# A change to a kernel

A Trainium2 kernel in raw Bass. Each change is traced through the code before it is run; then its result is given, and at the end why.

## The inputs

From the reference program:

~~~python
D_MODEL = 1024
BATCH = 1
SEQ = 256
DEPTH = 1
PLE_DIM = 256
GDN_HEADS = 4
GDN_DK = 128
GDN_DV = 128
CONV_WIDTH = 4
MLSTM_HEADS = 4
MLSTM_DQK = 64
MLSTM_DV = 128
CHUNK = 64
D_FF = -(-(8 * D_MODEL) // (3 * 256)) * 256
GDN_QK = GDN_HEADS * GDN_DK
GDN_V = GDN_HEADS * GDN_DV
ML_QK = MLSTM_HEADS * MLSTM_DQK
ML_V = MLSTM_HEADS * MLSTM_DV
IN_SIZES = (GDN_QK, GDN_QK, GDN_V, GDN_V, GDN_HEADS, GDN_HEADS,
            ML_QK, ML_QK, ML_V, ML_V, MLSTM_HEADS, MLSTM_HEADS,
            D_MODEL, D_MODEL)
IN_WIDTH = 2 * GDN_QK + 2 * GDN_V + 2 * GDN_HEADS + 2 * ML_QK + 2 * ML_V + 2 * MLSTM_HEADS + 2 * D_MODEL
CONV_CH = 2 * GDN_QK + GDN_V
NORM_EPS = 1e-6
DEPTH_2 = 2
N_MIXERS = 2
D_RNN = 128 * round(4 * D_MODEL / (3 * 128))
LRU_BLOCKS = 16
LRU_BLOCK = D_RNN // LRU_BLOCKS
LRU_C = 8.0
FOX_HEADS = 16
FOX_HEAD_DIM = D_MODEL // FOX_HEADS
QUERY_BLOCK = 128
PEER_HEADS = 8
PEER_KEYS = 128
PEER_EXPERTS = PEER_KEYS * PEER_KEYS
PEER_TOPK = 16
def setup_inputs(seed=0):
    out = dict(first_inputs(seed))
    for name, value in second_inputs(seed + 1).items():
        if name != "x":
            out[name + "_2"] = value
    return out
def setup_inputs(seed=0):
    import zlib
    import numpy as np
    out = dict(_drawn_inputs(seed))
    spreads = {}
    factors = {'gdn_norm': 2.963,
     'ml_i_bias': 64.0,
     'ml_norm': 3.13,
     'g_ple': 5.319,
     'l0_mix_norm_g_2': 3.135,
     'l0_lru_conv_b_2': 2.8,
     'l0_lru_ra_b_2': 8.0,
     'l0_lru_ri_b_2': 8.0,
     'l0_ffn_norm_g_2': 3.676,
     'l0_ffn_mod_b_2': 4.596,
     'l1_mix_norm_g_2': 8.0,
     'l1_mix_mod_b_2': 7.51,
     'l1_fox_q_norm_g_2': 8.0,
     'l1_fox_k_norm_g_2': 8.0,
     'l1_ffn_norm_g_2': 4.329,
     'l1_ffn_mod_b_2': 5.663}
    for name, (base, spread) in spreads.items():
        noise = np.random.default_rng([zlib.crc32(name.encode()), seed]).standard_normal(out[name].shape)
        drawn = base * np.exp(spread * noise) if base else spread * noise
        out[name] = __import__('jax').numpy.asarray(drawn.astype(out[name].dtype))
    for name, factor in factors.items():
        out[name] = (out[name] * factor).astype(out[name].dtype)
    return out
~~~

## The kernel

This version passes the check below. Parts that the changes do not touch are left out, as marked.

~~~python
from contextlib import ExitStack
import numpy as np
import concourse.bass as bass
from concourse import mybir
F32 = mybir.dt.float32
F32R = mybir.dt.float32r
U32 = mybir.dt.uint32
ACT = mybir.ActivationFunctionType
ALU = mybir.AluOpType
AX = mybir.AxisListType
P = 128
T = 256
TT = T // P
D = 1024
KD = D // P
EPS = 1e-6
BIG = 1e30
LOWEST = -3e38
RAW = 4
# ... lines 20 to 25 stand in the diff
FF = 2816
FFG = FF // P
BLK = 88
NBLK = 16
FH = 16
FE = 64
PH = 8
TOPK = 16
KEYS = 128
LEVELS = 7
MODS = 4
STREAM = [
# ... lines 38 to 43 left out
    ("peer0_q", 16, 1024, P, True), ("peer0_keys", 2, 1024, P, False), ("peer0_experts", 2 * KEYS, 1024, P, True),
    ("fox_qk", 16, 1024, P, True), ("fox_v", 8, 1024, P, True), ("fox_og", 8, 1024, P, True),
    ("fox_out", 8, 1024, P, True),
    ("peer1_q", 16, 1024, P, True), ("peer1_keys", 2, 1024, P, False), ("peer1_experts", 2 * KEYS, 1024, P, True),
]
DOWN = (8, 8, 6)
TILE0 = {}
CUT0 = {}
# ... lines 52 to 54 left out
    TILE0[_name] = _n
    _n += _count
    if _cut:
        CUT0[_name] = _q
# ... lines 59 to 63 left out
    elif _name in ("mod", "ple", "peer0_keys", "peer1_keys"):
# ... lines 65 to 91 left out
class Steps:
    def __init__(self, eng, sem, own):
        self.eng, self.sem, self.own, self.count, self.last = eng, sem, own, {}, None
    def did(self, ins, name=None):
        if isinstance(name, tuple):
            self.last = name
        else:
            name = name or self.own
            self.count[name] = self.count.get(name, 0) + 1
            self.last = (name, self.count[name])
        ins.then_inc(self.sem(self.last[0]), 1)
    def settle(self):
        self.eng.wait_ge(self.sem(self.last[0]), self.last[1])
# ... lines 105 to 114 left out
def count_outs():
# ... lines 116 to 141 left out
    for layer in range(2):
        stage(f"norm{5 + 2 * layer}", 1)
        stage(f"peer{layer}_q", 16)
        stage(f"peer{layer}_scores", 8)
        stage(f"peer{layer}_turn", TT)
        stage(f"peer{layer}_place", T // 4)
        if layer == 0:
# ... lines 149 to 154 left out
            for kind, h in fox_order():
                if kind != "values":
# ... lines 157 to 159 left out
OUT0 = count_outs()
def lru_out_of(kind, j):
    base = OUT0["lru"]
    if kind in ("x", "g"):
        return base + (2 * j if j == 0 else 2 + 4 * (j - 1)) + (kind == "g")
    return base + (4 * j + 4 if j < NBLK - 1 else 4 * NBLK - 2) + (kind == "ri")
USED0, _n = {}, 0
for _name, _count in (("mv", 2), ("mod", 24 * MODS), ("ffn_down", 2 * KD), ("lru_out", KD), ("peer0_experts", KEYS),
                      ("fox_v", 4), ("peer1_experts", KEYS)):
# ... lines 169 to 179 stand in the diff
        return ("hidden_ready", KEYS * int(name[4]) + s + 1) if kind == "u" else ("tiles_used", USED0[name] + s + 1)
    if name == "mod":
        return "tiles_used", USED0[name] + i + 1
    if name in ("mv", "fox_v"):
        return ("tiles_used", USED0[name] + i // 2 + 1) if i % 2 == 0 else ("outs", OUT0[name] + i + 1)
    if name == "ffn_down":
        m, part_ = i // 3, i % 3
        return ("tiles_used", USED0[name] + 2 * m + part_ + 1) if part_ < 2 else ("outs", OUT0[name] + m + 1)
    if name == "lru_out":
        return ("tiles_used", USED0[name] + i // 2 + 1) if i % 2 == 0 else ("outs", OUT0[name] + i // 2 + 1)
    if name == "lru_in":
        return "outs", lru_out_of("xg"[i % 2], i // 2) + 1
    if name.endswith("keys"):
        return "outs", OUT0[name.replace("keys", "scores")] + 6 + 2 * i
    per_tile = {"branch_a": 2, "branch_b": 2, "ple": 4}.get(name, 1)
    return "outs", OUT0[name] + per_tile * (i + 1)
# ... lines 196 to 200 left out
TILES = [(name, i) for name, count, _, _, _ in STREAM for i in range(count)]
CUTS = [(name, i) for name, count, _, _, cut in STREAM if cut for i in range(count)]
def raw_free(n):
    name, i = TILES[n]
    return ("low_done", CUT0[name] + i + 1) if name in CUT0 else tile_used(name, i)
def cut_free(q):
    return tile_used(*CUTS[q])
def build(nc, streams, xT, pT, consts, vecs, small_w, fox_f_w, lru_gate_w, out):
    with ExitStack() as ctx:
        sem = Signals(nc, ctx)
        def sb(name, shape, dt=F32):
            return ctx.enter_context(nc.sbuf_tensor(name, shape, dt))
        ring = sb("ring", [P, RAW, SLOT])
        high = sb("high", [P, CUT, SLOT], F32R)
        low = sb("low", [P, CUT, SLOT], F32R)
        x = sb("x", [P, KD, T])
        hs = sb("hs", [P, 2, KD, T], F32R)
        wts = sb("wts", [P, 3, 2, T], F32R)
# ... lines 219 to 228 left out
        routeT = sb("routeT", [P, 3, T])
        tiny = sb("tiny", [P, 512])
        with nc.sbuf_tensor("work", [P, KEYS * T], F32) as work:
            pass
        parts_ = ctx.enter_context(nc.sbuf_tensor("parts", [P, 2 * FFG * T], F32R))
        mm = ctx.enter_context(nc.psum_tensor("mm", [P, BANKS, 512], F32))
        ms = ctx.enter_context(nc.psum_tensor("ms", [P, 4, 512], F32))
        def cst(name):
            a_, b_ = CONST0[name]
# ... lines 238 to 243 left out
        ident, upper, ones, heads64, iota = cst("ident"), cst("upper"), cst("ones"), cst("heads"), cst("iota")
        free = [0]
        def area(n, at=None):
            a = free[0] if at is None else at
            free[0] = a + n
            assert free[0] <= KEYS * T
            return work[:, a:a + n]
# ... lines 251 to 276 left out
        X = area(8 * P).rearrange("p (j t) -> p j t", j=8)
# ... lines 278 to 314 left out
        fo = area(KD * T).rearrange("p (j t) -> p j t", j=KD)
        fsq = area(2 * KD * T)
        fd = area(TT * FH * P).rearrange("p (j c t) -> p j c t", j=FH, c=TT)
        fL = area(3 * 384).rearrange("p (j t) -> p j t", j=3)
        fP = area(3 * 384).rearrange("p (j t) -> p j t", j=3)
        fPT = area(3 * 384).rearrange("p (j t) -> p j t", j=3)
# ... lines 321 to 327 stand in the diff
        cand2 = area(PH * 256).rearrange("p (j n) -> p j n", j=PH)
        hot = area(PH * 256)
        hot2 = area(PH * 256)
        top = area(2 * PH * 16).rearrange("p (s j k) -> p j s k", j=PH, s=2)
        topi_flat = area(2 * PH * 16).bitcast(U32)
        topi = topi_flat.rearrange("p (s j k) -> p j s k", j=PH, s=2)
        topf_flat = area(2 * PH * 16)
        topf = topf_flat.rearrange("p (s j k) -> p j s k", j=PH, s=2)
        best = area(PH * 16).rearrange("p (j k) -> p j k", j=PH)
# ... lines 337 to 344 stand in the diff
        placed = work[:, :].rearrange("p (e t) -> p e t", e=KEYS)
        mix = scratch[:, 0:3 * T].rearrange("p (j t) -> p j t", j=3)
        hf = scratch[:, :].rearrange("p (j t) -> p j t", j=KD)
        onehot = scratch[:, :].rearrange("p (b s i n) -> p b s i n", b=2, s=2, i=4)
        def col(a, n):
            return tiny[:, a:a + n]
# ... lines 351 to 383 left out
        def tile_ready(eng, n):
            eng.wait_ge(sem(f"slot{n % RAW}_loaded"), 16 * (n // RAW + 1))
        def out_ready(eng, n):
            eng.wait_ge(sem("outs"), n + 1)
        def out_taken(eng, n):
            eng.wait_ge(sem(f"bank{n % BANKS}_taken"), n // BANKS + 1)
        def taken(n):
            return f"bank{n % BANKS}_taken", n // BANKS + 1
        block = ctx.enter_context(nc.Block())
        @block.sync
        def _(sp_):
# ... lines 395 to 400 left out
            for name, count, width, parts__, cut in STREAM:
                base, src = TILE0[name], streams[name]
                def load(n, which):
                    w = which.shape[-1]
                    sp_.dma_start(ring[0:parts__, n % RAW, 0:w], which).then_inc(sem(f"slot{n % RAW}_loaded"), 16)
                def load_one(i):
                    if base + i >= RAW:
                        what, value = raw_free(base + i - RAW)
                        sp_.wait_ge(sem(what), value)
                    if name == "ffn_down":
                        m, a_ = i // 3, i % 3 * SLOT
# ... lines 412 to 420 left out
                what, value = raw_free(base)
                with sp_.Fori(1, count // RAW) as r:
                    for j in range(RAW):
                        sp_.wait_ge(sem(what), r * RAW + (value + j - RAW))
# ... lines 425 to 429 left out
        def _(pe):
# ... lines 431 to 436 left out
            def slot(n):
                tile_ready(pe, n)
                return ring[:, n % RAW, :]
            def parts_of(name, i, width=SLOT):
                q = CUT0[name] + i
                pe.wait_ge(sem("high_done"), q + 1)
                return q, high[:, q % CUT, 0:width], low[:, q % CUT, 0:width]
            def low_ready(q):
                pe.wait_ge(sem("low_done"), q + 1)
# ... lines 446 to 457 left out
            def group(dst, pairs, first=True):
                for i, (a, b) in enumerate(pairs):
                    ins = pe.matmul(dst, a, b, start=first and i == 0, stop=i == len(pairs) - 1,
                                    skip_group_check=True)
# ... lines 462 to 482 left out
            def dense_tokens(stage, pairs):
                for p_ in range(pairs):
                    for half in range(2):
# ... lines 486 to 495 left out
                        if half == 0:
                            ins_.then_inc(sem("tiles_used"), 1)
# ... lines 498 to 503 left out
            def mods(count):
                for _ in range(2 * count):
# ... lines 506 to 513 left out
                    group(mm[:, MOD_BANK, i:i + 1], [(w[:, k * P:(k + 1) * P], csilu[:, k:k + 1]) for k in range(KD)]) \
                        .then_inc(sem("tiles_used"), 1)
# ... lines 516 to 596 left out
            for i in range(4):
                ins = pe.matmul(mm[:, 0, i * P:(i + 1) * P], XT[:, 2 * i, :], vb[:, 2 * i, :], start=True, stop=True,
                                skip_group_check=True)
            S.did(ins, "vn0_ready")
            for i in range(4):
                ins = pe.matmul(mm[:, 1, i * P:(i + 1) * P], kbg[:, i, :], XT[:, 2 * i + 1, :], start=True, stop=True,
                                skip_group_check=True)
# ... lines 604 to 606 left out
            for i in range(4):
                ins = pe.matmul(mm[:, 2, i * P:(i + 1) * P], kdec[:, i, :], vn[0][:, i, :], start=True, stop=True,
                                skip_group_check=True)
# ... lines 610 to 619 left out
            for i in range(4):
                dst = ms[:, i // 2, (i % 2) * T:(i % 2) * T + P]
                pe.matmul(dst, vn[0][:, i, :], attnT[:, 2 * i, :], start=True, stop=True, skip_group_check=True)
                dst = ms[:, i // 2, (i % 2) * T + P:(i % 2) * T + 2 * P]
# ... lines 624 to 639 left out
            for i in range(4):
                a, o = i // 2, 64 * (i % 2)
                pe.matmul(ms[:, i, 0:P], mq[o:o + 64, a, 0:P], mk[o:o + 64, a, 0:P], start=True, stop=True,
                          skip_group_check=True)
                ins = pe.matmul(ms[:, i, P:3 * P], mq[o:o + 64, a, P:2 * P], mk[o:o + 64, a, :], start=True, stop=True,
                                skip_group_check=True)
# ... lines 646 to 658 left out
            for i in range(4):
                dst = ms[:, i // 2, (i % 2) * T:(i % 2 + 1) * T]
                pe.matmul(dst, mv[:, 0, i * P:(i + 1) * P], ST[:, i, 0:2 * P], start=i % 2 == 0, stop=False,
                          skip_group_check=True)
# ... lines 663 to 687 left out
            for m in range(KD):
                dst = bank(OUT0["ffn_down"] + m)[:, 0:T]
                k0 = 0
                for i, rows in enumerate(DOWN):
# ... lines 692 to 694 left out
                    S.did(ins, "outs") if i == len(DOWN) - 1 else ins.then_inc(sem("tiles_used"), 1)
# ... lines 696 to 714 left out
            for j in range(NBLK):
                for b, kind in enumerate(("x", "g")):
                    q, wh, wl = parts_of("lru_in", 2 * j + b)
                    ws = [(wh[:, k * BLK:(k + 1) * BLK], wl[:, k * BLK:(k + 1) * BLK]) for k in range(KD)]
                    S.did(three_passes(bank(lru_out_of(kind, j))[0:BLK, 0:T], q, ws, hgroups), "outs")
# ... lines 720 to 723 left out
            for m in range(KD):
                dst = bank(OUT0["lru_out"] + m)[:, 0:T]
                for half in range(2):
# ... lines 727 to 729 left out
                    ins = three_passes(dst, q, ws, acts, first=half == 0, last=half == 1)
                    S.did(ins, "outs") if half == 1 else ins.then_inc(sem("tiles_used"), 1)
            def experts(L):
                norm(5 + 2 * L, True)
                h_ready(5 + 2 * L)
                dense(f"peer{L}_q", 16)
                w = [slot(TILE0[f"peer{L}_keys"] + i) for i in range(2)]
                out_taken(pe, OUT0[f"peer{L}_q"] + 15)
                for c in range(TT):
                    for g in range(4):
                        n = OUT0[f"peer{L}_scores"] + 4 * c + g
                        dst = bank(n)
                        for j in range(4 * g, 4 * g + 4):
                            ins = pe.matmul(dst[:, (j % 4) * P:(j % 4 + 1) * P], eq[:, j, c * P:(c + 1) * P],
# ... lines 744 to 749 stand in the diff
                    for s in range(3):
                        ins = pe.transpose(dst[:, s * P:(s + 1) * P], route[:, c, s, :], ident)
                    S.did(ins, "outs")
# ... lines 753 to 759 stand in the diff
                    ins.then_inc(sem("outs"), 1)
                with pe.Fori(0, T // 16) as r:
                    for j in range(4):
# ... lines 763 to 805 stand in the diff
            n = OUT0["fox_small"]
            pe.wait_ge(sem("wfox_loaded"), 16)
            S.did(token_gates(bank(n), wfox), "outs")
            n += 1
            pe.wait_ge(sem("fox_logf"), 1)
            dst = bank(n)
            group(dst[:, 0:16], [(upper, ffs[:, 0, :])])
            ins = group(dst[:, 16:32], [(upper, ffs[:, 1, :]), (ones, ffs[:, 0, :])])
            S.did(ins, "outs")
# ... lines 815 to 817 left out
            for j in range(8):
                n = OUT0["fox_squares"] + j
                pe.wait_ge(sem("fox_sq"), j // 4 + 1)
                S.did(pe.matmul(bank(n), heads64, fsq[:, j * 512:(j + 1) * 512], start=True, stop=True), "outs")
            pe.wait_ge(sem("fox_diag"), 1)
            pe.wait_ge(sem("fox_normal"), 2)
            for kind, hd in fox_order():
                a, o = hd // 2, 64 * (hd % 2)
                if kind == "scores":
                    dst = bank(OUT0[f"fox_scores{hd}"])
                    group(dst[:, 0:P], [(fq3[o:o + 64, a, 0:P], fk3[o:o + 64, a, 0:P]), (ones, fd[:, hd, 0, :])])
                    ins = group(dst[:, P:3 * P], [(fq3[o:o + 64, a, P:2 * P], fk3[o:o + 64, a, :]),
                                                  (ones, fd[:, hd, :, :].rearrange("p c t -> p (c t)"))])
                    S.did(ins, "outs")
                elif kind == "turn":
                    dst = bank(OUT0[f"fox_turn{hd}"])
# ... lines 834 to 837 left out
                else:
# ... lines 839 to 841 left out
                    dst = ms[o:o + 64, a % 4, 0:T]
                    pe.matmul(dst, fv[:, 0, hd * FE:(hd + 1) * FE], fPT[:, hd % 3, 0:2 * P], start=True, stop=False,
                              skip_group_check=True)
# ... lines 845 to 850 left out
        def _(act):
# ... lines 852 to 874 left out
            def ahead(stage, t, more=CUT - 1):
                end = min(CUT0[stage] + t + more, RUN_END[stage])
                while cuts_made[0] <= end:
# ... lines 878 to 881 left out
                    if q >= CUT:
                        what, value = cut_free(q - CUT)
                        act.wait_ge(sem(what), value)
                    rows, width = tile_shape(name, i)
                    act.activation(high[0:rows, q % CUT, 0:width], ring[0:rows, n_ % RAW, 0:width], ACT.Copy) \
                        .then_inc(sem("high_done"), 1)
                    cuts_made[0] += 1
            def evacuate(n, dst, func=ACT.Copy, m=P, width=T):
                out_ready(act, n)
                src = mm[0:m, n % BANKS, 0:width]
                if len(dst.shape) == 3:
                    src = src.rearrange("p (j n) -> p j n", n=P)
# ... lines 894 to 992 left out
            def lru_act(j):
# ... lines 994 to 999 left out
                S.did(act.activation(li[0:BLK, j, :], mm[0:BLK, n % BANKS, 0:T], ACT.Sigmoid,
                                     bias=v("ri_b", j, j + 1, BLK)), taken(n))
                out_taken(act, lru_out_of("ra", j))
# ... lines 1003 to 1015 left out
            out_taken(act, lru_out_of("g", NBLK - 1))
            S.did(act.activation(lg[0:BLK], lg[0:BLK], ACT.Gelu), "lru_gelu")
            def experts(L):
                ahead(f"peer{L}_q", 0)
                squares(5 + 2 * L)
                root(5 + 2 * L)
                high_parts(5 + 2 * L)
                for j in range(16):
                    ahead(f"peer{L}_q", j)
                    evacuate(OUT0[f"peer{L}_q"] + j, eq[:, j, :])
                for c in range(TT):
# ... lines 1027 to 1035 stand in the diff
                n0 = OUT0[f"peer{L}_place"]
# ... lines 1037 to 1074 stand in the diff
            squares(6)
            root(6)
            high_parts(6)
            act.wait_ge(sem("fox_nz"), 1)
            S.did(act.activation(ffe, ffn_, ACT.Exp))
            S.settle()
            S.did(act.activation(ffl, ffe, ACT.Ln, bias=1.0), "fox_ln")
# ... lines 1082 to 1094 left out
            for i in range(FH + 2):
                if i < FH:
# ... lines 1097 to 1100 left out
                    act.activation(fP[:, b, 0:P], fL[:, b, 0:P], ACT.Exp, bias=fnm[:, b, 0:1],
                                   accum_out=fsum[:, b, 0:1])
                    S.did(act.activation(fP[:, b, P:3 * P], fL[:, b, P:3 * P], ACT.Exp, bias=fnm[:, b, 1:2],
# ... lines 1104 to 1110 left out
        @block.gpsimd
        def _(pool):
            def cut_low(rows, width, raw_slot, cut_slot):
                pool.tensor_tensor(low[0:rows, cut_slot, 0:width], ring[0:rows, raw_slot, 0:width],
                                   high[0:rows, cut_slot, 0:width].bitcast(F32), ALU.subtract) \
                    .then_inc(sem("low_done"), 1)
            def cut_one(name, i):
# ... lines 1118 to 1123 stand in the diff
                if not name.endswith("experts"):
                    for i in range(count):
# ... lines 1126 to 1137 stand in the diff
        def _(dve):
            S = Steps(dve, sem, "dve_step")
            def tt(out_, a, b, op, name=None):
                S.did(dve.tensor_tensor(out_, a, b, op), name)
            def ts(out_, a, s1, s2, op0, op1=None, name=None):
                S.did(dve.tensor_scalar(out_, a, s1, s2, op0, *([op1] if op1 is not None else [])), name)
            def stt(out_, a, s, b, op0, op1, name=None, **kw):
                S.did(dve.scalar_tensor_tensor(out=out_, in0=a, scalar=s, in1=b, op0=op0, op1=op1, **kw), name)
            def bank(n, m=P, width=T):
                out_ready(dve, n)
                return mm[0:m, n % BANKS, 0:width]
            def norm(i, gain):
                n = OUT0[f"norm{i}"]
                src = bank(n)
                if i >= 1:
                    S.settle()
                ts(rstd[:, :], src, 1.0 / D, EPS, ALU.mult, ALU.add, taken(n))
# ... lines 1155 to 1159 left out
                for k in range(KD):
                    dst, name = (x, "x_done" if k == KD - 1 else None) if i == 3 else (hf, "h_scaled")
                    stt(dst[:, k, :], x[:, k, :], gain[:, k:k + 1], rstd[:, :], ALU.mult, ALU.mult, name)
# ... lines 1163 to 1182 left out
            src = bank(n, width=32).rearrange("p (c j) -> p c j", c=TT)
# ... lines 1184 to 1345 left out
            dve.wait_ge(sem("tiles_used"), USED0["mod"] + 24 * MODS)
# ... lines 1347 to 1361 left out
            def residual(stage, gate=None):
                for j in range(KD):
                    n = OUT0[stage] + j
                    src = bank(n)
# ... lines 1366 to 1373 left out
            for j in range(FFG):
                out_taken(dve, OUT0["ffn_up"] + 2 * j)
                n = OUT0["ffn_up"] + 2 * j + 1
                src = bank(n)
# ... lines 1378 to 1381 left out
            for j in range(KD):
                n = OUT0["ple"] + j
                out_taken(dve, OUT0["ple_gate"] + j)
                src = bank(n)
# ... lines 1386 to 1427 left out
            out_taken(dve, lru_out_of("ri", NBLK - 1))
            S.settle()
            ts(lr[0:BLK], lt[0:BLK], 1.0, None, ALU.add)
# ... lines 1431 to 1435 left out
            ts(lc[0:BLK], lr[0:BLK], 2.0, -1.0, ALU.mult, ALU.add)
# ... lines 1437 to 1440 left out
            for j in range(NBLK):
                S.did(dve.tensor_tensor_scan(lr[0:BLK, j, :], lc[0:BLK, j, :], li[0:BLK, j, :], 0.0, ALU.mult, ALU.add))
# ... lines 1443 to 1445 left out
                tt(lt[0:BLK, j, :], lr[0:BLK, j, :], lg[0:BLK, j, :], ALU.mult)
                cut_parts(ys[0:BLK, 0, j, :], ys[0:BLK, 1, j, :], lt[0:BLK, j, :], "lru_y")
            residual("lru_out", mod[:, 16:24])
            def experts(L):
                i = 1 + 2 * L
                norm(5 + 2 * L, modg[:, 8 * i:8 * i + 8])
# ... lines 1452 to 1493 stand in the diff
                    stt(x[:, m, :], ms[:, m // 2, (m % 2) * T:(m % 2 + 1) * T], g, x[:, m, :], ALU.mult, ALU.add,
                        "x_done" if m == KD - 1 else None)
            def route_tile(L, c):
                for g in range(4):
                    out_taken(dve, OUT0[f"peer{L}_scores"] + 4 * c + g)
                if c or L:
                    S.settle()
                def best16(vals, idx, src, spare, count):
                    for rnd in range(2):
                        s = src if rnd == 0 else spare
                        lo, hi = 8 * rnd, 8 * rnd + 8
                        for j in range(count):
                            S.did(dve.max(vals(j)[:, lo:hi], s(j)))
                        S.settle()
                        for j in range(count):
                            S.did(dve.max_index(idx(j)[:, lo:hi], vals(j)[:, lo:hi], s(j)))
                        if rnd == 0:
                            for j in range(count):
                                S.did(dve.match_replace(spare(j), vals(j)[:, 0:8], src(j), LOWEST))
# ... lines 1513 to 1518 left out
                for j in range(PH):
                    tt(cand4[:, j], top[:, j, 0, :].unsqueeze(2).to_broadcast([P, 16, 16]),
                       top[:, j, 1, :].unsqueeze(1).to_broadcast([P, 16, 16]), ALU.add)
                S.settle()
                besti3 = besti.rearrange("p (j k) -> p j k", j=PH)
                best16(lambda j: best[:, j, :], lambda j: besti3[:, j, :],
# ... lines 1525 to 1533 stand in the diff
                for s in range(2):
                    hot3 = hot.rearrange("p (q a) -> p q a", a=16)
                    tt(hot3, partf[:, s, :].unsqueeze(2).to_broadcast([P, P, 16]),
                       iota[:, 0:16].unsqueeze(1).to_broadcast([P, P, 16]), ALU.is_equal)
                    S.settle()
                    hot4 = hot.rearrange("p (j k a) -> p j k a", j=PH, k=16)
                    prod = hot2.rearrange("p (j k a) -> p j k a", j=PH, k=16)
                    for j in range(PH):
                        tt(prod[:, j], hot4[:, j], topf[:, j, s, :].unsqueeze(1).to_broadcast([P, 16, 16]), ALU.mult)
# ... lines 1543 to 1554 stand in the diff
            n = OUT0["fox_small"]
            src = bank(n, width=32).rearrange("p (c j) -> p c j", c=TT)
            tt(ffz, src, v("fox_fb").unsqueeze(1).to_broadcast([P, TT, 16]), ALU.add, taken(n))
            S.settle()
            ts(ffs, ffz, -1.0, None, ALU.mult)
            S.settle()
# ... lines 1561 to 1564 left out
            tt(ffs, ffs, ffl, ALU.add)
# ... lines 1566 to 1568 left out
            S.did(dve.tensor_copy(fcum, bank(n, width=32).rearrange("p (c j) -> p c j", c=TT)), taken(n))
# ... lines 1570 to 1577 left out
            for s, f in enumerate((fq, fk)):
# ... lines 1579 to 1594 left out
            for i in range(FH + 4):
                if i < FH:
                    b = i % 3
                    n = OUT0[f"fox_scores{i}"]
                    src = bank(n, width=384)
# ... lines 1600 to 1645 left out
def kernel(**inputs):
# ... lines 1647 to 1678 left out
    for L in range(2):
        s[f"peer{L}_q"] = columns(a[f"l{L}_peer_q_w_2"])
        keys = np.stack([a[f"l{L}_peer_subkey1_2"], a[f"l{L}_peer_subkey2_2"]], 1)
# ... lines 1682 to 1738 left out
~~~

## The check

Each version is built for the chip and then run in the instruction-level simulator with its race detector on. The run must end, and the outputs must be finite and agree with the reference within bounds. A version can fail by a data race, a semaphore race, a deadlock, NaN or inf, wrong values, a read of memory that it has not written, or a refusal by the build. The simulator fills memory that was never written with NaN and refuses most reads of bytes that still belong to an earlier tile.

## Change 1, to the kernel above

~~~diff
--- before.py
+++ after.py
@@ -20,6 +20,7 @@
 CUT = 3
 SLOT = 1024
 UNROLL = 6
+EARLY = 36
 LAG = 2
 BANKS = 4
 GH = 4
@@ -169,11 +170,16 @@
     USED0[_name] = _n
     _n += _count
 def expert_tile(i):
+    if i < EARLY:
+        return "u", i
+    if i < 2 * EARLY:
+        return "v", i - EARLY
+    i -= 2 * EARLY
     if i < LAG:
-        return "u", i
-    if i >= 2 * KEYS - LAG:
-        return "v", i - KEYS
-    return ("u", LAG + (i - LAG) // 2) if (i - LAG) % 2 == 0 else ("v", (i - LAG) // 2)
+        return "u", EARLY + i
+    if i >= 2 * (KEYS - EARLY) - LAG:
+        return "v", EARLY + i - (KEYS - EARLY)
+    return ("u", EARLY + LAG + (i - LAG) // 2) if (i - LAG) % 2 == 0 else ("v", EARLY + (i - LAG) // 2)
 def tile_used(name, i):
     if name.endswith("experts"):
         kind, s = expert_tile(i)
@@ -321,7 +327,7 @@
         fy = area(2 * T).rearrange("p (j t) -> p j t", j=2)
         fq3 = fq.rearrange("p (j t) -> p j t", j=KD)
         fk3 = fk.rearrange("p (j t) -> p j t", j=KD)
-        eq = area(16 * T, 0).rearrange("p (j t) -> p j t", j=16)
+        eq = area(16 * T, EARLY * T).rearrange("p (j t) -> p j t", j=16)
         es = area(TT * 16 * KEYS).rearrange("p (c j n) -> p c j n", c=TT, j=16)
         es2 = area(16 * KEYS).rearrange("p (j n) -> p j n", j=16)
         cand = area(PH * 256).rearrange("p (j n) -> p j n", j=PH)
@@ -337,8 +343,8 @@
         besti = area(PH * 16).bitcast(U32)
         part = area(2 * PH * 16).bitcast(U32).rearrange("p (s k) -> p s k", s=2)
         partf = area(2 * PH * 16).rearrange("p (s k) -> p s k", s=2)
-        shifted = area(PH * 16).rearrange("p (j k) -> p j k", j=PH)
-        expo = area(PH * 16).rearrange("p (j k) -> p j k", j=PH)
+        shifted = area(TT * PH * 16).rearrange("p (c j k) -> p c j k", c=TT, j=PH)
+        expo = area(TT * PH * 16).rearrange("p (c j k) -> p c j k", c=TT, j=PH)
         sums = area(PH)
         rsums = area(PH)
         route = area(TT * 3 * P).rearrange("p (c s k) -> p c s k", c=TT, s=3)
@@ -744,6 +750,37 @@
                                             w[j // 8][:, (j % 8) * P:(j % 8 + 1) * P], start=True, stop=True,
                                             skip_group_check=True)
                         S.did(ins, "outs")
+                q0 = CUT0[f"peer{L}_experts"]
+                body = 2 * UNROLL
+                def products(dsts, i, r, acts_of, first):
+                    q = (q0 + i) % CUT
+                    pe.wait_ge(sem("high_done"), r * body + (q0 + i + 1))
+                    for s_, (a_, b_) in enumerate(((0, 0), (0, 1), (1, 0))):
+                        if s_ == 2:
+                            pe.wait_ge(sem("low_done"), r * body + (q0 + i + 1))
+                        w_ = (high, low)[a_][:, q, :]
+                        for k in range(KD):
+                            ins_ = pe.matmul(dsts[k], w_[:, k * P:(k + 1) * P], acts_of(b_, k),
+                                             start=first(k) and s_ == 0, stop=False, skip_group_check=True)
+                    return ins_
+                def hidden(s_, i, r, steps, first=False):
+                    if not first:
+                        pe.wait_ge(sem("hidden_taken"), r * steps + (KEYS * L + s_ - 3 + 1))
+                    products([mm[:, s_ % 3, 0:T]] * KD, i, r, lambda b_, k: hs[:, b_, k, :],
+                             lambda k: k == 0).then_inc(sem("hidden_ready"), 1)
+                def values(s_, i, r, steps, first=False):
+                    pe.wait_ge(sem("weighted"), r * steps + (KEYS * L + s_ + 1))
+                    products([ms[:, m // 2, (m % 2) * T:(m % 2 + 1) * T] for m in range(KD)], i, r,
+                             lambda b_, k: wts[:, s_ % 3, b_, :],
+                             lambda k: first and k % 2 == 0).then_inc(sem("tiles_used"), 1)
+                for j in range(4):
+                    out_taken(pe, OUT0[f"peer{L}_scores"] + 4 + j)
+                for j in range(body):
+                    hidden(j, j, 0, 0, first=j < 3)
+                with pe.Fori(1, EARLY // body) as r:
+                    for j in range(body):
+                        hidden(j, j, r, body)
+                pe.wait_ge(sem("hidden_taken"), KEYS * L + EARLY)
                 for c in range(TT):
                     dst = bank(OUT0[f"peer{L}_turn"] + c)
                     pe.wait_ge(sem("routed"), TT * L + c + 1)
@@ -753,7 +790,8 @@
                 n0 = OUT0[f"peer{L}_place"]
                 def place(n, wait_taken, wait_hot, b):
                     pe.wait_ge(sem(taken(n)[0]), wait_taken)
-                    pe.wait_ge(sem("onehots"), wait_hot)
+                    pe.wait_ge(sem("first_onehots"), wait_hot)
+                    pe.wait_ge(sem("second_onehots"), wait_hot)
                     for i in range(4):
                         ins = pe.matmul(mm[:, n % BANKS, i * P:(i + 1) * P], onehot[:, b, 0, i, :],
                                         onehot[:, b, 1, i, :], start=True, stop=True, skip_group_check=True)
@@ -763,43 +801,25 @@
                         place(n0 + j, r + (n0 + j) // BANKS, r * 4 + (T // 4 * L + j + 1), j % 2)
                 for j in range(4):
                     out_taken(pe, n0 + T // 4 - 4 + j)
-                q0 = CUT0[f"peer{L}_experts"]
-                def products(dsts, i, r, ws_of, acts_of, first):
-                    q = (q0 + i) % CUT
-                    pe.wait_ge(sem("high_done"), r * (2 * UNROLL) + (q0 + i + 1))
-                    for s_, (a_, b_) in enumerate(((0, 0), (0, 1), (1, 0))):
-                        if s_ == 2:
-                            pe.wait_ge(sem("low_done"), r * (2 * UNROLL) + (q0 + i + 1))
-                        w = (high, low)[a_][:, q, :]
-                        for k in range(KD):
-                            ins_ = pe.matmul(dsts[k], w[:, k * P:(k + 1) * P], acts_of(b_, k),
-                                             start=first(k) and s_ == 0, stop=False, skip_group_check=True)
-                    return ins_
-                def hidden(j, i, r, wait_free):
-                    if wait_free is not None:
-                        pe.wait_ge(sem("hidden_taken"), wait_free)
-                    products([mm[:, j % 3, 0:T]] * KD, i, r, None, lambda b_, k: hs[:, b_, k, :],
-                             lambda k: k == 0).then_inc(sem("hidden_ready"), 1)
-                def values(j, i, r, first):
-                    pe.wait_ge(sem("weighted"), r * UNROLL + (KEYS * L + j + 1))
-                    products([ms[:, m // 2, (m % 2) * T:(m % 2 + 1) * T] for m in range(KD)], i, r, None,
-                             lambda b_, k: wts[:, j % 3, b_, :],
-                             lambda k: first and k % 2 == 0).then_inc(sem("tiles_used"), 1)
+                for j in range(body):
+                    values(j, EARLY + j, 0, 0, first=j == 0)
+                with pe.Fori(1, EARLY // body) as r:
+                    for j in range(body):
+                        values(j, EARLY + j, r, body)
                 def step(j, r, first=False):
-                    i = j if first and j < LAG else 2 * j - LAG
-                    hidden(j, i, r, None if first and j < 3 else r * UNROLL + (KEYS * L + j - 3 + 1))
+                    hidden(EARLY + j, 2 * EARLY + (j if first and j < LAG else 2 * j - LAG), r, UNROLL)
                     if not (first and j < LAG):
-                        values(j - LAG, i + 1, r, first and j == LAG)
+                        values(EARLY + j - LAG, 2 * EARLY + 2 * j - LAG + 1, r, UNROLL)
                 for j in range(UNROLL):
                     step(j, 0, True)
-                with pe.Fori(1, KEYS // UNROLL) as r:
+                last = (KEYS - EARLY) // UNROLL
+                with pe.Fori(1, last) as r:
                     for j in range(UNROLL):
                         step(j, r)
-                last = KEYS // UNROLL
-                for j in range(KEYS - last * UNROLL):
+                for j in range(KEYS - EARLY - last * UNROLL):
                     step(j, last)
                 for s_ in range(KEYS - LAG, KEYS):
-                    values(s_, KEYS + s_, 0, False)
+                    values(s_, KEYS + s_, 0, 0)
             experts(0)
             norm(6, True)
             h_ready(6)
@@ -1027,9 +1047,26 @@
                     for g in range(4):
                         evacuate(OUT0[f"peer{L}_scores"] + 4 * c + g, es[:, c, 4 * g:4 * g + 4, :], width=512)
                 ahead(f"peer{L}_experts", 0)
-                for c in range(TT):
-                    act.wait_ge(sem("best_shifted"), TT * L + c + 1)
-                    S.did(act.activation(expo, shifted, ACT.Exp), "best_exp")
+                q0, t0 = CUT0[f"peer{L}_experts"], TILE0[f"peer{L}_experts"]
+                body = 2 * UNROLL
+                def cut_high(i, r, used=None):
+                    act.wait_ge(sem(f"slot{(t0 + i) % RAW}_loaded"), r * (16 * body // RAW) + 16 * ((t0 + i) // RAW + 1))
+                    if used is not None:
+                        act.wait_ge(sem(used[0]), used[1])
+                    act.activation(high[:, (q0 + i) % CUT, :], ring[:, (t0 + i) % RAW, :], ACT.Copy) \
+                        .then_inc(sem("high_done"), 1)
+                def early(j, r):
+                    act.wait_ge(sem("hidden_ready"), r * body + (KEYS * L + j + 1))
+                    dst = placed[:, bass.ds(r * body + j, 1), :]
+                    act.activation(dst.rearrange("p e t -> p (e t)"), mm[:, j % 3, 0:T], ACT.Gelu) \
+                        .then_inc(sem("hidden_taken"), 1)
+                    cut_high(j + CUT, r)
+                for part_ in range(TT):
+                    with act.Fori(*((0, EARLY // body - 1) if part_ == 0 else (EARLY // body - 1, EARLY // body))) as r:
+                        for j in range(body):
+                            early(j, r)
+                    act.wait_ge(sem("best_shifted"), TT * L + part_ + 1)
+                    S.did(act.activation(expo[:, part_], shifted[:, part_], ACT.Exp), "best_exp")
                 for c in range(TT):
                     n = OUT0[f"peer{L}_turn"] + c
                     evacuate(n, routeT[:, :, c * P:(c + 1) * P], width=384)
@@ -1037,38 +1074,44 @@
                 with act.Fori(0, T // 16) as r:
                     for j in range(4):
                         act.wait_ge(sem("outs"), r * 4 + (n0 + j + 1))
-                        dst = placed[:, :, bass.ds(r * 16 + 4 * j, 4)].rearrange("p e t -> p t e")
-                        act.activation(dst, mm[:, (n0 + j) % BANKS, :].rearrange("p (t e) -> p t e", t=4), ACT.Copy) \
-                            .then_inc(sem(taken(n0 + j)[0]), 1)
-                q0, t0 = CUT0[f"peer{L}_experts"], TILE0[f"peer{L}_experts"]
-                def cut_high(i, r):
-                    act.wait_ge(sem(f"slot{(t0 + i) % RAW}_loaded"),
-                                r * (16 * 2 * UNROLL // RAW) + 16 * ((t0 + i) // RAW + 1))
-                    ahead_ = 0 if isinstance(r, int) else UNROLL
-                    what, value = cut_free(q0 + i + 2 * ahead_ - CUT)
-                    act.wait_ge(sem(what), r * UNROLL + (value - ahead_))
-                    act.activation(high[:, (q0 + i) % CUT, :], ring[:, (t0 + i) % RAW, :], ACT.Copy) \
-                        .then_inc(sem("high_done"), 1)
-                def gelu(j, r, first=False):
-                    act.wait_ge(sem("hidden_ready"), r * UNROLL + (KEYS * L + j + 1))
-                    if not (first and j < 3):
-                        act.wait_ge(sem("weighted"), r * UNROLL + (KEYS * L + j - 3 + 1))
+                        dst = placed[:, EARLY:KEYS, bass.ds(r * 16 + 4 * j, 4)].rearrange("p e t -> p t e")
+                        src = mm[:, (n0 + j) % BANKS, :].rearrange("p (t e) -> p t e", t=4)
+                        act.activation(dst, src[:, :, EARLY:KEYS], ACT.Copy).then_inc(sem("place_copied"), 1)
+                with act.Fori(0, EARLY // body) as r:
+                    for j in range(body):
+                        cut_high(EARLY + j + CUT, r, ("tiles_used", r * body + (USED0[f"peer{L}_experts"] + j + 1)))
+                def gelu(j, r):
+                    act.wait_ge(sem("hidden_ready"), r * UNROLL + (KEYS * L + EARLY + j + 1))
+                    act.wait_ge(sem("weighted"), r * UNROLL + (KEYS * L + EARLY + j - 3 + 1))
                     act.activation(mix[:, j % 3, :], mm[:, j % 3, 0:T], ACT.Gelu).then_inc(sem("hidden_taken"), 1)
+                def two_highs(j, r):
+                    for i in (2 * j + 1, 2 * j + 2):
+                        if i < CUT or (isinstance(r, int) and r * body + i >= 2 * (KEYS - EARLY)):
+                            continue
+                        what, value = cut_free(q0 + 2 * EARLY + i + body - CUT)
+                        if isinstance(r, int) and r == 0:
+                            what, value = cut_free(q0 + 2 * EARLY + i - CUT)
+                        elif isinstance(r, int):
+                            what, value = cut_free(q0 + 2 * EARLY + r * body + i - CUT)
+                        else:
+                            value = r * UNROLL + (value - UNROLL)
+                        cut_high(2 * EARLY + i, r, (what, value))
                 for j in range(UNROLL):
-                    gelu(j, 0, True)
-                    for i in ((3,) if j == 0 else (4,) if j == 1 else (2 * j + 1, 2 * j + 2)):
-                        cut_high(i, 0)
-                with act.Fori(1, KEYS // UNROLL) as r:
+                    gelu(j, 0)
+                    if j == 0:
+                        cut_high(2 * EARLY + 3, 0)
+                    elif j == 1:
+                        cut_high(2 * EARLY + 4, 0)
+                    else:
+                        two_highs(j, 0)
+                last = (KEYS - EARLY) // UNROLL
+                with act.Fori(1, last) as r:
                     for j in range(UNROLL):
                         gelu(j, r)
-                        cut_high(2 * j + 1, r)
-                        cut_high(2 * j + 2, r)
-                last = KEYS // UNROLL
-                for j in range(KEYS - last * UNROLL):
+                        two_highs(j, r)
+                for j in range(KEYS - EARLY - last * UNROLL):
                     gelu(j, last)
-                    for i in (2 * j + 1, 2 * j + 2):
-                        if 2 * UNROLL * last + i < 2 * KEYS:
-                            cut_high(2 * UNROLL * last + i, 0)
+                    two_highs(j, last)
                 cuts_made[0] = q0 + 2 * KEYS
             experts(0)
             ahead("fox_qk", 0)
@@ -1118,6 +1161,17 @@
                 q, n = CUT0[name] + i, TILE0[name] + i
                 pool.wait_ge(sem("high_done"), q + 1)
                 cut_low(*tile_shape(name, i), n % RAW, q % CUT)
+            def second_onehots(L):
+                for c in range(TT):
+                    out_taken(pool, OUT0[f"peer{L}_turn"] + c)
+                n0 = OUT0[f"peer{L}_place"]
+                with pool.Fori(0, T // 16) as r:
+                    for j in range(4):
+                        pool.wait_ge(sem("outs"), r * 4 + (n0 + j - 2 + 1))
+                        keys = routeT[:, 1, bass.ds(r * 16 + 4 * j, 4)]
+                        pool.tensor_tensor(onehot[:, j % 2, 1, :, :], iota.unsqueeze(1).to_broadcast([P, 4, P]),
+                                           keys.unsqueeze(2).to_broadcast([P, 4, P]), ALU.is_equal) \
+                            .then_inc(sem("second_onehots"), 1)
             for name, count, _, _, is_cut in STREAM:
                 if not is_cut:
                     continue
@@ -1126,12 +1180,18 @@
                         cut_one(name, i)
                     continue
                 q0, t0, body = CUT0[name], TILE0[name], 2 * UNROLL
-                for i in range(body):
+                def loop(first, last):
+                    with pool.Fori(first, last) as r:
+                        for i in range(body):
+                            pool.wait_ge(sem("high_done"), r * body + (q0 + i + 1))
+                            cut_low(P, SLOT, (t0 + i) % RAW, (q0 + i) % CUT)
+                loop(0, EARLY // body)
+                for i in range(EARLY, EARLY + CUT):
                     cut_one(name, i)
-                with pool.Fori(1, count // body) as r:
-                    for i in range(body):
-                        pool.wait_ge(sem("high_done"), r * body + (q0 + i + 1))
-                        cut_low(P, SLOT, (t0 + i) % RAW, (q0 + i) % CUT)
+                second_onehots(int(name[4]))
+                for i in range(EARLY + CUT, EARLY + body):
+                    cut_one(name, i)
+                loop(EARLY // body + 1, count // body)
                 for i in range(count // body * body, count):
                     cut_one(name, i)
         @block.vector
@@ -1452,42 +1512,58 @@
                 for c in range(TT):
                     route_tile(L, c)
                 for c in range(TT):
+                    slot_weights(L, c)
+                for c in range(TT):
                     out_taken(dve, OUT0[f"peer{L}_turn"] + c)
-                def onehots(r, j, b, used):
-                    if used is not None:
-                        dve.wait_ge(sem("outs"), used)
+                n0 = OUT0[f"peer{L}_place"]
+                def onehots(r, j):
+                    dve.wait_ge(sem("outs"), r * 4 + (n0 + j - 2 + 1))
                     for k in range(4):
                         t = r * 16 + (4 * j + k)
-                        dve.tensor_scalar(onehot[:, b, 0, k, :], iota, routeT[:, 0, bass.ds(t, 1)],
-                                          routeT[:, 2, bass.ds(t, 1)], ALU.is_equal, ALU.mult)
-                        ins = dve.tensor_scalar(onehot[:, b, 1, k, :], iota, routeT[:, 1, bass.ds(t, 1)], None,
-                                                ALU.is_equal)
-                    ins.then_inc(sem("onehots"), 1)
-                n0 = OUT0[f"peer{L}_place"]
-                with dve.Fori(0, T // 16) as r:
+                        ins = dve.tensor_scalar(onehot[:, j % 2, 0, k, :], iota, routeT[:, 0, bass.ds(t, 1)],
+                                                routeT[:, 2, bass.ds(t, 1)], ALU.is_equal, ALU.mult)
+                    ins.then_inc(sem("first_onehots"), 1)
+                def weigh_early(r, j):
+                    dve.wait_ge(sem("place_copied"), r * 4 + (T // 4 * L + j + 1))
+                    units = placed[:, 0:EARLY, bass.ds(r * 16 + 4 * j, 4)].rearrange("p e t -> p t e")
+                    weights = mm[:, (n0 + j) % BANKS, :].rearrange("p (t e) -> p t e", t=4)[:, :, 0:EARLY]
+                    dve.tensor_tensor(units, weights, units, ALU.mult).then_inc(sem(taken(n0 + j)[0]), 1)
+                dve.wait_ge(sem("hidden_taken"), KEYS * L + EARLY)
+                for j in range(4):
+                    onehots(0, j)
+                    if j >= 2:
+                        weigh_early(0, j - 2)
+                with dve.Fori(1, T // 16) as r:
                     for j in range(4):
-                        onehots(r, j, j % 2, r * 4 + (n0 + j - 2 + 1))
-                def weigh(j, r, first=False):
-                    s_ = KEYS * L + j + 1
-                    dve.wait_ge(sem("hidden_taken"), r * UNROLL + s_)
-                    g = placed[:, bass.ds(r * UNROLL + j, 1), :].rearrange("p e t -> p (e t)")
-                    dve.tensor_tensor(mix[:, j % 3, :], mix[:, j % 3, :], g, ALU.mult).then_inc(sem("hidden_weighted"), 1)
-                    if not (first and j < 3):
-                        dve.wait_ge(sem("tiles_used"), r * UNROLL + (USED0[f"peer{L}_experts"] + j - 3 + 1))
-                    dve.wait_ge(sem("hidden_weighted"), r * UNROLL + s_)
-                    dve.tensor_copy(wts[:, j % 3, 0, :], mix[:, j % 3, :]).then_inc(sem("weighted_high"), 1)
-                    dve.wait_ge(sem("weighted_high"), r * UNROLL + s_)
-                    dve.tensor_tensor(wts[:, j % 3, 1, :], mix[:, j % 3, :], wts[:, j % 3, 0, :].bitcast(F32),
+                        onehots(r, j)
+                        weigh_early(r, j - 2)
+                for j in (2, 3):
+                    weigh_early(T // 16 - 1, j)
+                def cut_weighted(j, src, r, s_):
+                    dve.wait_ge(sem("tiles_used"), r * UNROLL + (USED0[f"peer{L}_experts"] + s_ - 3 + 1))
+                    dve.tensor_copy(wts[:, j % 3, 0, :], src).then_inc(sem("weighted_high"), 1)
+                    dve.wait_ge(sem("weighted_high"), r * UNROLL + (KEYS * L + s_ + 1))
+                    dve.tensor_tensor(wts[:, j % 3, 1, :], src, wts[:, j % 3, 0, :].bitcast(F32),
                                       ALU.subtract).then_inc(sem("weighted"), 1)
-                for j in range(4):
+                def units(s_, r):
+                    return placed[:, bass.ds(r * UNROLL + s_, 1), :].rearrange("p e t -> p (e t)")
+                def weigh(j, r):
+                    dve.wait_ge(sem("hidden_taken"), r * UNROLL + (KEYS * L + EARLY + j + 1))
+                    dve.tensor_tensor(mix[:, j % 3, :], mix[:, j % 3, :], units(EARLY + j, r), ALU.mult) \
+                        .then_inc(sem("hidden_weighted"), 1)
+                    dve.wait_ge(sem("hidden_weighted"), r * UNROLL + ((KEYS - EARLY) * L + j + 1))
+                    cut_weighted(j, mix[:, j % 3, :], r, EARLY + j)
+                for j in range(BANKS):
                     out_taken(dve, n0 + T // 4 - 4 + j)
-                for j in range(UNROLL):
-                    weigh(j, 0, True)
-                with dve.Fori(1, KEYS // UNROLL) as r:
+                with dve.Fori(0, EARLY // UNROLL) as r:
+                    for j in range(UNROLL):
+                        cut_weighted(j, units(j, r), r, j)
+                last = (KEYS - EARLY) // UNROLL
+                with dve.Fori(0, last) as r:
                     for j in range(UNROLL):
                         weigh(j, r)
-                for j in range(KEYS - KEYS // UNROLL * UNROLL):
-                    weigh(j, KEYS // UNROLL)
+                for j in range(KEYS - EARLY - last * UNROLL):
+                    weigh(j, last)
                 dve.wait_ge(sem("tiles_used"), USED0[f"peer{L}_experts"] + KEYS)
                 for m in range(KD):
                     g = mod[:, 24 * i + 16 + m:24 * i + 17 + m]
@@ -1525,9 +1601,7 @@
                        lambda j: cand[:, j, :], lambda j: cand2[:, j, :], PH)
                 ts(part[:, 0, :], besti, 4, None, ALU.logical_shift_right)
                 ts(part[:, 1, :], besti, 15, None, ALU.bitwise_and)
-                if c or L:
-                    dve.wait_ge(sem("best_exp"), TT * L + c)
-                tt(shifted, best, best[:, :, 0:1].to_broadcast([P, PH, 16]), ALU.subtract, "best_shifted")
+                tt(shifted[:, c], best, best[:, :, 0:1].to_broadcast([P, PH, 16]), ALU.subtract, "best_shifted")
                 S.settle()
                 S.did(dve.tensor_copy(partf, part))
                 S.settle()
@@ -1543,12 +1617,14 @@
                     S.settle()
                     S.did(dve.tensor_reduce(route[:, c, s, :], hot2.rearrange("p (q a) -> p q a", a=16), AX.X,
                                             ALU.add))
+            def slot_weights(L, c):
                 dve.wait_ge(sem("best_exp"), TT * L + c + 1)
-                S.did(dve.tensor_reduce(sums, expo, AX.X, ALU.add))
+                S.settle()
+                S.did(dve.tensor_reduce(sums, expo[:, c], AX.X, ALU.add))
                 S.settle()
                 S.did(dve.reciprocal(rsums, sums))
                 S.settle()
-                tt(route[:, c, 2, :].rearrange("p (j k) -> p j k", j=PH), expo,
+                tt(route[:, c, 2, :].rearrange("p (j k) -> p j k", j=PH), expo[:, c],
                    rsums.unsqueeze(2).to_broadcast([P, PH, 16]), ALU.mult, "routed")
             experts(0)
             norm(6, modg[:, 16:24])
~~~

### Trace

1. The hunks in order.
 - `EARLY = 36`. `expert_tile` now gives u0..35, v0..35, then an interleaved run from tile 72.
 - `eq` moves to `EARLY * T`. `shifted` and `expo` gain an axis c.
 - PE: `products`, `hidden` and `values` move up, 36 hiddens run before the turns, and `place` waits on two onehot semaphores. Then come 36 values and the interleaved steps.
 - ACT: `early` writes `placed[0:36]`, the place copy covers 36..127, there is a cut loop for the v tiles, then `gelu` with `two_highs`.
 - Pool: `second_onehots`, and split low loops.
 - DVE: `slot_weights`, `onehots`, `weigh_early`, `cut_weighted`, `weigh`.

2. Does the work area fit, and is it free? `eq` covers 9216..13312, `es` ends at 17408, `es2` at 19456. `cand` and `cand2` end at 23552, `hot` and `hot2` at 27648. The three top buffers end at 28416, `best` and `besti` at 28672, `part` and `partf` at 29184, `shifted` and `expo` at 29696, and `route` at 30480. That is below 32768. `placed[:, 0:36]` is 0..9216, just below `eq`, so early Gelu writes do not touch routing buffers.

3. Could early hiddens overwrite unread scores? PE runs `out_taken(pe, OUT0[...scores] + 4 + j)` for four banks first. `hidden` then uses banks 0..2 with `hidden_taken` at s-3+1. Turns wait for `hidden_taken` at `KEYS * L + EARLY`. Closed.

4. Early high cuts. `ahead` makes tiles 0..2. `early(j, r)` waits for `hidden_ready` of j, then cuts j+3 into that same slot. The loops (0,2) and (2,3) with 12 each cut 3..38. The loaded wait advances by 16*12//4 = 48 per trip, matching three reuses of a slot. Pool's `loop(0, 3)` covers 0..35, then 36..38, then the onehots, then 39..47, then `loop(4, 21)` to 251, then 252..255. Complete.

5. Place pipeline. `onehots(r, j)` on DVE and Pool's copy both wait for `outs` of place j-2, so buffer j%2 is free. ACT copies columns 36..127 and raises `place_copied`. DVE then reads the same bank, multiplies into `placed[0:36]` and raises the bank's taken semaphore. PE rewrites the bank only after that, so there is no bank collision between ACT and DVE. Place 4 needs weigh 0, which DVE issues right after onehots 2, and onehots 2 needs place 0 only: no cycle. `weigh_early` has one PSUM input and one SBUF input, within the limit the Trainium skill's PSUM page gives for VectorE. `route` is overwritten only after `outs` of a place, behind the transposes.

6. Routing without the removed `best_exp` wait. `shifted[:, c]` and `expo[:, c]` are now separate per c, and `slot_weights` waits for `best_exp` at TT*L+c+1. The wait went with a shared buffer that no longer exists.

7. V tiles. The ACT loop cuts 39..74, each on `tiles_used` of value j, the previous holder of the slot. `values(j, EARLY + j, ...)` uses q%3 with 36%3 = 0 and 12%3 = 0. The counts of `weighted_high` (128 per layer) and `hidden_weighted` (92) agree with the DVE waits.

8. Interleaved highs, with k' for tile 72+k. The v loop has left 0',1',2' made. Trip 0: `cut_high(2 * EARLY + 3, 0)` at j=0 and +4 at j=1, then `two_highs` gives 5',6' at j=2, 7',8' at j=3, 9',10' at j=4, 11',12' at j=5. `high_done` stands at q0+72+13.

9. Loop trip r=1, j=0: `two_highs(0, r)` runs `for i in (2 * j + 1, 2 * j + 2)`, so i = 1, 2. Does the guard apply only to trip 0? It reads `if i < CUT or (isinstance(r, int) and ...)`: `continue`. The first clause does not look at r, and CUT = 3, so both are skipped. The removed code ran `cut_high(2 * j + 1, r)` and `cut_high(2 * j + 2, r)` unconditionally in the loop. Tiles 13' and 14' are never cut.

10. What follows at r=1, j=1? PE's step 0 used 10' and 11', and step 1 runs hidden on 12', already cut. ACT passes gelu 1 and takes i=3, tile 15'. It waits for the loaded semaphore of the ring slot of 15', and its cut_free is 12', satisfied. It writes high slot 2 and raises `high_done` to q0+72+14.

11. That count is what Pool waits for as tile 13'. Pool's loop has only `pool.wait_ge(sem("high_done"), r * body + (q0 + i + 1))`, then `cut_low` reads `ring[..., (t0 + i) % RAW, ...]` and the stale high slot 0. Does anything order the DMA of 13' before that read? In the passing scheme ACT's own loaded wait for the same tile did it. ACT has now waited for 15', another ring slot with another semaphore. SP waited only on `low_done` to issue loads. The Trainium skill's DMA page says two DMAs through one queue are not ordered in completion and that only the full completion semaphore of a DMA shows its data landed. So no wait for the full count of the DMA that fills the ring slot of 13' stands before Pool's read of it, likely a race. The same wait is missing for 14', signalled by the cut of 16'.

12. If that read were tolerated, the run continues with wrong tiles. Trip 1 performs 10 cuts, leaving `high_done` at q0+72+23. Trip 2, j=0: hidden on 22' needs +23 and passes. Then PE's values on 23' needs +24. ACT skips i=1,2 and at j=1 waits for `hidden_ready` of 24', which PE issues after values on 23'. Neither moves: a hang, later than step 11.

13. Other candidates before trip 1: `mix` shares scratch with `onehot`, but late Gelu waits for `hidden_ready` of unit 36, issued after all places. `gelu(0)` needs `weighted` 34, already met by the early units. PSUM start flags fall on value 0 only, once per bank. Nothing fails earlier.

14. Weighing: the skipped cuts are certain on every schedule. The first effect expected is Pool reading ring tile 13' with no wait on its own completion behind it, likely a data race in layer 0. The hang in trip 2 comes second, and would be the outcome only if the detector took DMAs on one queue as ordered. Wrong values are masked by both.

Verdict before the run: it fails with a data race (chance of passing: 3 in 100).

### Result

The version was refused by the build.

~~~text
AssertionError: tensor_tensor on nc.gpsimd: is_equal with in0 dt.float32, in1 dt.float32 and out dt.float32 has no Pool-engine datapath: with a floating-point out the Pool engine runs only pow, or add, subtract and mult on floating-point inputs (neuron-cc: NCC_IBIR766 "the Pool engine only supports pow/add/subtract/mult for float TensorTensor", or NCC_IXCG966 / NCC_IXCG083 when in0 is a 32- or 64-bit integer); use nc.vector.tensor_tensor
  line 1810, in kernel: build(nc, {name: dram[f"w_{name}"] for name in s}, *(dram[k] for k in (
  line 1154, in build: @block.gpsimd
  line 1191, in _: second_onehots(int(name[4]))
  line 1172, in second_onehots: pool.tensor_tensor(onehot[:, j % 2, 1, :, :], iota.unsqueeze(1).to_broadcast([P, 4, P]),
~~~

## Trying a fix

The message refuses `pool.tensor_tensor(onehot[:, j % 2, 1, :, :], ..., ALU.is_equal)`, line 1172, reached from `second_onehots(int(name[4]))`, line 1191: with float32 inputs and output, Pool has only pow, add, subtract and mult. The change moved this compare from the Vector engine in its Pool hunk. The other printed Pool compute, `cut_low`, subtracts, so it is legal. The repair can build the second one-hot on an engine with the compare and still raise `second_onehots` once per place. DVE's `onehots` already has the wait on `outs` and the removed `tensor_scalar` form. Steps 9 to 12 name a second fault: `i < CUT` ignores the trip, so `two_highs` skips tiles 13' and 14'. Its bound must use `r * body + i`, and only for integer trips.

~~~diff
--- before.py
+++ after.py
@@ -1087,5 +1087,5 @@
                 def two_highs(j, r):
                     for i in (2 * j + 1, 2 * j + 2):
-                        if i < CUT or (isinstance(r, int) and r * body + i >= 2 * (KEYS - EARLY)):
+                        if isinstance(r, int) and not CUT <= r * body + i < 2 * (KEYS - EARLY):
                             continue
                         what, value = cut_free(q0 + 2 * EARLY + i + body - CUT)
@@ -1162,15 +1162,4 @@
                 pool.wait_ge(sem("high_done"), q + 1)
                 cut_low(*tile_shape(name, i), n % RAW, q % CUT)
-            def second_onehots(L):
-                for c in range(TT):
-                    out_taken(pool, OUT0[f"peer{L}_turn"] + c)
-                n0 = OUT0[f"peer{L}_place"]
-                with pool.Fori(0, T // 16) as r:
-                    for j in range(4):
-                        pool.wait_ge(sem("outs"), r * 4 + (n0 + j - 2 + 1))
-                        keys = routeT[:, 1, bass.ds(r * 16 + 4 * j, 4)]
-                        pool.tensor_tensor(onehot[:, j % 2, 1, :, :], iota.unsqueeze(1).to_broadcast([P, 4, P]),
-                                           keys.unsqueeze(2).to_broadcast([P, 4, P]), ALU.is_equal) \
-                            .then_inc(sem("second_onehots"), 1)
             for name, count, _, _, is_cut in STREAM:
                 if not is_cut:
@@ -1189,5 +1178,4 @@
                 for i in range(EARLY, EARLY + CUT):
                     cut_one(name, i)
-                second_onehots(int(name[4]))
                 for i in range(EARLY + CUT, EARLY + body):
                     cut_one(name, i)
@@ -1523,5 +1511,8 @@
                         ins = dve.tensor_scalar(onehot[:, j % 2, 0, k, :], iota, routeT[:, 0, bass.ds(t, 1)],
                                                 routeT[:, 2, bass.ds(t, 1)], ALU.is_equal, ALU.mult)
+                        second = dve.tensor_scalar(onehot[:, j % 2, 1, k, :], iota, routeT[:, 1, bass.ds(t, 1)], None,
+                                                   ALU.is_equal)
                     ins.then_inc(sem("first_onehots"), 1)
+                    second.then_inc(sem("second_onehots"), 1)
                 def weigh_early(r, j):
                     dve.wait_ge(sem("place_copied"), r * 4 + (T // 4 * L + j + 1))
~~~

Pool keeps only its subtract, and each DVE `onehots` call raises both semaphores once, so `place` sees 64 counts of each per layer. The late high cuts now run from 3' to 183' without a gap: 12 in every looped trip and three in the tail. No buffer grows and the new DVE writes follow the same `outs` wait. The remaining risk is a fault in the large reordering that the build refusal hid, or a left-out line that depends on the old tile order. Chance of passing: 82 in 100.

The patched version passed the check.

The run confirms that the build takes the version with both onehots on DVE and that the check then passes; the patched version was not run on a chip. The patch cures the fault for the check. It gives up Pool's share of the onehots and so their overlap with DVE; `second_onehots` survives as a second count from the same engine. The cause's "Its bound must use `r * body + i`" is false: trip 0 calls `two_highs` only from j=2, where i is at least 5, so dropping `i < CUT` would also do. The `onehots` of the failing version has the wait on `outs` but no line for the second one-hot: its `tensor_scalar` stands among the removed lines, and the patch restores it. No run tested the two repairs apart.

## Why change 1 failed

The rule that decides the case comes from the message: with a floating-point output, Pool's `tensor_tensor` is limited to a short list of arithmetic operations, and a comparison is not on it. Before the change the lines were safe because the vector engine made both onehots. In `two_highs`, `i` counts from the start of a trip, so a bound meant for the first tiles of the run must not be applied to `i` alone in later trips.

On a chip. The build refuses this version, so no program exists and nothing reaches a chip.

The trace in hindsight. Step 5 went wrong. It called the new Pool instruction "Pool's copy" and tested only its wait on `outs`. The printed line is a two-input `pool.tensor_tensor` ending in `ALU.is_equal`, and no step asked whether Pool has that operation for float operands. `F32` is the default of `sb` and the dtype of `work`. The comparison had also just moved from `dve.tensor_scalar` to an engine whose other printed tensor operation is `ALU.subtract`, which should have prompted the question before any schedule was traced.

Steps 9 to 12 named a second fault, the guard that skips two high cuts in each looped trip. It stands in the failing version, and the recount of 13 then 23 highs holds. The patched version tests `r * body + i` instead, so it does not have the fault. The predicted race, and the hang in trip 2, were never run. Step 14 ranked that fault first although a build refusal comes before any simulated event, and for the same reason "Nothing fails earlier" in step 13 is false.

To carry over. When a change puts an elementwise operation on Pool, check the ALU operation together with its input and output dtypes against what Pool accepts, before tracing semaphores; here float `is_equal` is refused and `subtract` is not.
